# A change to a kernel

A Trainium2 kernel in Tile for eight cores. Each change is traced through the code before it is run; then its result is given, and at the end why.

## The inputs

From the reference program:

~~~python
D_MODEL = 1024
BATCH = 1
SEQ = 2048
DEPTH = 1
ATTN_HEADS = 8
HEAD_DIM = 64
ATTN_WIDTH = ATTN_HEADS * HEAD_DIM
GMLP_GROUPS = 4
GMLP_GROUP_DIM = 128
GMLP_WIDTH = GMLP_GROUPS * GMLP_GROUP_DIM
MIX_WIDTH = ATTN_WIDTH + GMLP_WIDTH
IN_WIDTH = 3 * ATTN_WIDTH + 2 * GMLP_WIDTH
CHUNK = 128
WINDOW_DILATIONS = ((128, 1), (512, 4), (2048, 16))
BLOCK = 128
D_FF = 4 * D_MODEL
EPS = 1e-6
kernel_name = "hybrid_dilated_attn_gmlp_block"
_first_inputs = setup_float32
_narrow_inputs = setup_float32
_drawn_inputs = setup_float32
def setup_float32(seed: int = 0) -> dict:
    key = jax.random.key(0)
    ks = jax.random.split(key, 16)
    f32 = jnp.float32
    def nrm(k, shape, scale):
        return jax.random.normal(k, shape, f32) * scale
    L = DEPTH
    return {
        "x": jax.random.normal(ks[0], (BATCH, SEQ, D_MODEL), f32),
        "norm1_g": 1.0 + nrm(ks[1], (L, D_MODEL), 0.02),
        "w_in": nrm(ks[2], (L, D_MODEL, IN_WIDTH), D_MODEL ** -0.5),
        "q_norm_g": 1.0 + nrm(ks[3], (L, HEAD_DIM), 0.02),
        "k_norm_g": 1.0 + nrm(ks[4], (L, HEAD_DIM), 0.02),
        "ln_v_g": 1.0 + nrm(ks[5], (L, GMLP_GROUPS, GMLP_GROUP_DIM), 0.02),
        "ln_v_b": nrm(ks[6], (L, GMLP_GROUPS, GMLP_GROUP_DIM), 0.02),
        "w_spatial": nrm(ks[7], (L, GMLP_GROUPS, CHUNK, CHUNK), CHUNK ** -0.5),
        "b_spatial": 1.0 + nrm(ks[8], (L, GMLP_GROUPS, CHUNK), 0.1),
        "attn_out_g": 1.0 + nrm(ks[9], (L, ATTN_WIDTH), 0.02),
        "gmlp_out_g": 1.0 + nrm(ks[10], (L, GMLP_WIDTH), 0.02),
        "w_out": nrm(ks[11], (L, MIX_WIDTH, D_MODEL), MIX_WIDTH ** -0.5),
        "norm2_g": 1.0 + nrm(ks[12], (L, D_MODEL), 0.02),
        "w_ff1": nrm(ks[13], (L, D_MODEL, D_FF), D_MODEL ** -0.5),
        "w_ff2": nrm(ks[14], (L, D_FF, D_MODEL), D_FF ** -0.5),
    }
def setup_float32(seed=0):
    import zlib
    import numpy as np
    out = dict(_first_inputs(seed))
    spreads = {}
    factors = {'q_norm_g': 4.551,
     'k_norm_g': 5.818,
     'ln_v_g': 8.0,
     'ln_v_b': 8.0,
     'attn_out_g': 5.419,
     'gmlp_out_g': 5.092,
     'norm2_g': 3.817}
    for name, (base, spread) in spreads.items():
        noise = np.random.default_rng([zlib.crc32(name.encode()), seed]).standard_normal(out[name].shape)
        drawn = base * np.exp(spread * noise) if base else spread * noise
        out[name] = __import__('jax').numpy.asarray(drawn.astype(out[name].dtype))
    for name, factor in factors.items():
        out[name] = (out[name] * factor).astype(out[name].dtype)
    return out
def setup_float32(seed=0):
    out = dict(_narrow_inputs(seed))
    wider = {'ln_v_g': 4.29, 'ln_v_b': 4.1, 'b_spatial': 3.53, 'attn_out_g': 3.97, 'gmlp_out_g': 3.99}
    for name, times in wider.items():
        mean = out[name].mean()
        out[name] = (mean + times * (out[name] - mean)).astype(out[name].dtype)
    return out
def setup_float32(seed=0):
    import zlib
    import numpy as np
    out = dict(_drawn_inputs(seed))
    spreads = {}
    factors = {}
    for name, (base, spread) in spreads.items():
        noise = np.random.default_rng([zlib.crc32(name.encode()), seed]).standard_normal(out[name].shape)
        drawn = base * np.exp(spread * noise) if base else spread * noise
        out[name] = __import__('jax').numpy.asarray(drawn.astype(out[name].dtype))
    for name, factor in factors.items():
        out[name] = (out[name] * factor).astype(out[name].dtype)
    return out
def setup_inputs():
    return {k: jnp.asarray(v).astype(jnp.bfloat16) for k, v in setup_float32(0).items()}
~~~

## The kernel

This version passes the check below.

~~~python
import numpy as np
import ml_dtypes
import concourse.bass as bass
from concourse import mybir
BF = mybir.dt.bfloat16
FH = mybir.dt.float16
F32 = mybir.dt.float32
ACT = mybir.ActivationFunctionType
ALU = mybir.AluOpType
E = mybir.EngineType
AX = mybir.AxisListType.X
EPS = 1e-6
LNEXP = "natural_log_exp_and_others"
NEG = -1e30
GROUPS = [list(range(8))]
def input_shard_spec():
    return {"x": (None, ("core_a", "core_b", "hbm"), None)}
def _mask_tables():
    p = np.arange(128)
    r, i = p // 32, p % 32
    t = 4 * i + r
    m = np.zeros((128, 2, 416), np.float32)
    kk = np.arange(160)
    d4 = (kk[None] >= i[:, None]) & (kk[None] <= i[:, None] + 128)
    k = np.arange(128)
    prev = k[None] >= t[:, None]
    diag = k[None] <= t[:, None]
    full = np.concatenate([d4, prev, diag], axis=1)
    m[:, 0] = np.where(full, 0.0, NEG)
    first = np.concatenate([d4, np.zeros_like(prev), diag], axis=1)
    m[:, 1] = np.where(first, 0.0, NEG)
    d16 = np.where(np.arange(32)[None] <= i[:, None], 0.0, NEG)
    q = np.arange(128)
    tri = np.concatenate([q[:, None] <= q[None], q[:, None] >= q[None]], axis=1)
    return m.reshape(128, 832), d16, np.where(tri, 0.0, NEG)
def _aug_tables():
    tok = np.arange(2048)
    c = (tok // 4) % 4
    onehot = (c[None] == np.arange(4)[:, None]).astype(np.float32)
    qp = (onehot * 32768.0).reshape(4, 16, 32, 4).transpose(0, 1, 3, 2).reshape(4, 2048)
    ka = np.where(onehot > 0, 0.0, -32768.0)
    return np.stack([qp, ka], axis=1)
def kernel(tc, ins, outs):
    nc = tc.nc
    out = outs[0]
    masks, mask16, tri = _mask_tables()
    aug = _aug_tables()
    pack = np.concatenate([np.eye(128), tri, mask16, masks], axis=1).astype(ml_dtypes.bfloat16)
    d_pack = nc.inline_tensor(pack, name="c_pack")
    d_identh = nc.inline_tensor(np.eye(128, dtype=np.float16), name="c_identh")
    d_aug = nc.inline_tensor(aug.astype(np.float16), name="c_aug")
    with (
        tc.sbuf_pool(name="w", bufs=1) as wp,
        tc.sbuf_pool(name="work", bufs=2) as kp,
        tc.psum_pool(name="ps", bufs=1) as ps,
        tc.manual_schedule(engines={E.PE, E.Activation, E.DVE, E.Pool, E.SP}),
    ):
        x = [wp.tile([128, 1024], BF, name=f"x{b}") for b in range(2)]
        for b in range(2):
            nc.sync.dma_start(x[b][:], ins["x"][0, 128 * b : 128 * b + 128, :])
        cst = wp.tile([128, 1248], BF, name="cst")
        identh = wp.tile([128, 128], FH, name="identh")
        rows = wp.tile([30, 128], BF, name="rows")
        nc.scalar.dma_start(cst[:], d_pack[:])
        nc.scalar.dma_start(identh[:], d_identh[:])
        ident, mT, mk16, mk = cst[:, 0:128], cst[:, 128:384], cst[:, 384:416], cst[:, 416:1248]
        nc.scalar.preload_act_table_set(LNEXP)
        w_in = ins["w_in"][0].rearrange("(c p) n -> p c n", p=128)
        win = {}
        for i in (0, 1, 2, 4, 3):
            win[i] = wp.tile([128, 8, 512], BF, name=f"win{i}", tag="w8", bufs=12)
            for h in range(2):
                nc.sync.dma_start(win[i][:, 4 * h : 4 * h + 4, :], w_in[:, 4 * h : 4 * h + 4, 512 * i : 512 * i + 512])
        eps = wp.tile([128, 1], F32, name="eps")
        nc.vector.memset(eps[:], EPS)
        ones = wp.tile([128, 1], BF, name="ones")
        nc.vector.memset(ones[:], 1.0)
        for name, at, n in (
            ("norm1_g", 0, 8), ("norm2_g", 8, 8), ("attn_out_g", 16, 4), ("gmlp_out_g", 20, 4),
        ):
            nc.gpsimd.dma_start(rows[at : at + n, :], ins[name][0].rearrange("(c p) -> c p", p=128))
        nc.gpsimd.dma_start(rows[24:28, :], ins["b_spatial"][0])
        for name, at in (("q_norm_g", 28), ("k_norm_g", 29)):
            nc.gpsimd.dma_start(
                rows[at : at + 1, :].rearrange("a (h d) -> a h d", h=2),
                ins[name][:, :].unsqueeze(1).to_broadcast([1, 2, 64]),
            )
        qT = wp.tile([128, 2048], FH, name="qT")
        qP = wp.tile([128, 2048], FH, name="qP")
        kT = wp.tile([128, 2048], FH, name="kT")
        kA = wp.tile([128, 2048], FH, name="kA")
        nc.gpsimd.memset(qP[64:128, :], 0.0)
        nc.gpsimd.memset(kA[64:128, :], 0.0)
        nc.gpsimd.dma_start(qP[64:68, :], d_aug[:, 0])
        nc.gpsimd.dma_start(kA[64:68, :], d_aug[:, 1])
        wsp = wp.tile([128, 4, 128], BF, name="wsp")
        nc.gpsimd.dma_start(wsp[:], ins["w_spatial"][0].rearrange("g t s -> t g s"))
        lng = wp.tile([128, 512], BF, name="lng")
        lnb = wp.tile([128, 512], BF, name="lnb")
        nc.gpsimd.dma_start(lng[:], ins["ln_v_g"][0].rearrange("g c -> (g c)").unsqueeze(0).to_broadcast([128, 512]))
        nc.gpsimd.dma_start(lnb[:], ins["ln_v_b"][0].rearrange("g c -> (g c)").unsqueeze(0).to_broadcast([128, 512]))
        nc.gpsimd.memset(qT[64:128, :], 0.0)
        nc.gpsimd.memset(kT[64:128, :], 0.0)
        nc.gpsimd.memset(kT[96:97, :], 64.0)
        V = wp.tile([128, 48, 128], BF, name="V")
        nc.gpsimd.affine_select(
            out=wsp[:], in_=wsp[:], pattern=[[0, 4], [-1, 128]], base=0, channel_multiplier=1,
            compare_op=ALU.is_ge, fill=0.0,
        )
        nc.gpsimd.memset(V[:, :, 64:128], 1.0)
        def rstd(dst, src, scale):
            nc.scalar.activation(dst, src, ACT.Ln, bias=eps[:], scale=scale)
            nc.scalar.activation(dst, dst, ACT.Exp, scale=-0.5)
        turn = [0]
        def pst(shape, dt, name):
            turn[0] += 1
            tag = ("t", "t", "p", "o")[turn[0] % 4]
            return ps.tile(shape, dt, name=name, tag=tag, bufs=2 if tag == "t" else 1)
        sends = [wp.tile([64, 8, 256], FH if i < 2 else BF, name=f"send{i}", tag="b4", bufs=7) for i in range(3)]
        hT = wp.tile([128, 8, 256], FH, name="hT", tag="b4", bufs=7)
        vT = wp.tile([64, 2048], BF, name="vT", tag="b4", bufs=7)
        s1 = [wp.tile([128, 1], F32, name=f"s1_{b}") for b in range(2)]
        hs = []
        for b in range(2):
            junk = kp.tile([128, 1024], BF, name="junk", bufs=1)
            nc.scalar.activation(junk[:], x[b][:], ACT.Square, accum_out=s1[b][:])
            rstd(s1[b][:], s1[b][:], 1.0 / 1024)
            h = kp.tile([128, 1024], FH, name="h")
            nc.vector.tensor_scalar(h[:], x[b][:], s1[b][:], None, op0=ALU.mult)
            hs.append(h)
        vec = wp.tile([128, 30], F32, name="vec")
        gq = wp.tile([128, 2], F32, name="gq")
        for b in range(2):
            for half in range(2):
                pt = pst([128, 4, 128], FH, "pt")
                for c in range(4):
                    cc = 4 * half + c
                    nc.tensor.transpose(pt[:, c, :], hs[b][:, 128 * cc : 128 * cc + 128], identh[:])
                if b == 0 and half == 0:
                    pv = ps.tile([128, 32], BF, name="pv", tag="big", bufs=2)
                    nc.tensor.transpose(pv[:, 0:30], rows[:], ident[0:30, 0:30])
                    nc.vector.tensor_copy(vec[:], pv[:, 0:30])
                    nc.vector.tensor_scalar(gq[:, 0:1], vec[:, 28:29], 0.125, None, op0=ALU.mult)
                    nc.vector.tensor_copy(gq[:, 1:2], vec[:, 29:30])
                for c in range(4):
                    cc = 4 * half + c
                    dst = hT[:, cc, 128 * b : 128 * b + 128]
                    if half:
                        nc.vector.tensor_scalar(dst, pt[:, c, :], vec[:, cc : cc + 1], None, op0=ALU.mult)
                    else:
                        nc.scalar.activation(dst, pt[:, c, :], ACT.Copy, scale=vec[:, cc : cc + 1])
        def project(i):
            pj = ps.tile([128, 2, 512], F32, name="big", bufs=2)
            for b in range(2):
                for c in range(8):
                    nc.tensor.matmul(
                        pj[:, b, :], lhsT=hT[:, c, 128 * b : 128 * b + 128], rhs=win[i][:, c, :],
                        start=c == 0, stop=c == 7,
                    )
            return pj
        def evacuate(i, pj):
            nats = []
            for b in range(2):
                nat = kp.tile([128, 512], FH if i < 2 else BF, name=f"nat{i}", tag="nat", bufs=4)
                if i < 2:
                    sq = kp.tile([128, 512], F32, name="sq", bufs=1)
                    nc.scalar.activation(sq[:], pj[:, b, :], ACT.Square)
                    ss = kp.tile([128, 8], F32, name="ss")
                    nc.vector.tensor_reduce(out=ss[:], in_=sq[:].rearrange("p (h d) -> p h d", h=8), op=ALU.add, axis=AX)
                    rstd(ss[:], ss[:], 1.0 / 64)
                    nc.vector.tensor_tensor(
                        out=nat[:].rearrange("p (h d) -> p h d", h=8),
                        in0=pj[:, b, :].rearrange("p (h d) -> p h d", h=8),
                        in1=ss[:].unsqueeze(2).to_broadcast([128, 8, 64]), op=ALU.mult,
                    )
                elif b == 0:
                    nc.scalar.activation(nat[:], pj[:, b, :], ACT.Copy)
                else:
                    nc.vector.tensor_copy(nat[:], pj[:, b, :])
                nats.append(nat)
            return nats
        def flip(i, nats):
            for b in range(2):
                pt = pst([128, 4, 128], FH if i < 2 else BF, "pt")
                for j in range(4):
                    nc.tensor.transpose(pt[:, j, :], nats[b][:, 128 * j : 128 * j + 128], identh[:] if i < 2 else ident)
                for e in range(2):
                    src = pt[64 * e : 64 * e + 64, :, :]
                    dst = sends[i][:, e::2, 128 * b : 128 * b + 128]
                    if i < 2:
                        sc = gq[64 * e : 64 * e + 64, i : i + 1]
                        if b == 0:
                            nc.vector.tensor_scalar(dst, src, sc, None, op0=ALU.mult)
                        else:
                            nc.scalar.activation(dst, src, ACT.Copy, scale=sc)
                    elif b == 0:
                        nc.vector.tensor_copy(dst, src)
                    else:
                        nc.scalar.copy(dst, src)
        recvs = [qT[0:64, :], kT[0:64, :], vT[:, :]]
        with tc.collective(replica_groups=GROUPS, shared_outs=[qT[:], kT[:], vT[:]], sems=3) as cc:
            incs = []
            def send(i):
                dst = recvs[i].rearrange("p (r f) -> p r f", r=8)
                incs.append(cc.remote_dma_broadcast_einops(
                    dst, sends[i][:], remote_sem=cc.sems[i], rearrange="R P S F -> S P R F",
                ))
            nq = evacuate(0, project(0))
            nk = evacuate(1, project(1))
            flip(0, nq)
            send(0)
            nv = evacuate(2, project(2))
            flip(1, nk)
            send(1)
            pg = project(4)
            flip(2, nv)
            send(2)
            pw = pst([128, 4, 128], BF, "pw")
            for g in range(4):
                nc.tensor.transpose(pw[:, g, :], wsp[:, g, :], ident)
            wsT = wp.tile([128, 4, 128], BF, name="wsT")
            nc.vector.tensor_copy(wsT[:], pw[:])
            pu = project(3)
            gg = wp.tile([128, 2, 512], F32, name="gg", tag="b4", bufs=7)
            uu = wp.tile([128, 2, 512], BF, name="uu")
            for b in range(2):
                nc.scalar.activation(gg[:, b, :], pg[:, b, :], ACT.Gelu_apprx_tanh)
            for b in range(2):
                nc.scalar.activation(uu[:, b, :], pu[:, b, :], ACT.Gelu_apprx_tanh)
            nc.scalar.preload_act_table_set(LNEXP)
            for i in range(3):
                cc.wait_inc(cc.sems[i], incs[i], acquire=[recvs[i]])
        wo = [wp.tile([128, 4, 1024], BF, name=f"wout{i}", tag="w8", bufs=12) for i in range(2)]
        nc.gpsimd.tensor_copy(wo[1][0:1, 0, 0:1], vT[0:1, 0:1])
        w_out = ins["w_out"][0].rearrange("(c p) n -> p c n", p=128)
        for h in (2, 3, 0, 1):
            nc.sync.dma_start(wo[h // 2][:, 2 * (h % 2) : 2 * (h % 2) + 2, :], w_out[:, 2 * h : 2 * h + 2, :])
        w1 = []
        w_ff1 = ins["w_ff1"][0].rearrange("(c p) n -> p c n", p=128)
        def load_w1(i, after=None):
            w1.append(wp.tile([128, 8, 512], BF, name=f"w1_{i}", tag="w8", bufs=12))
            if after is not None:
                nc.gpsimd.tensor_copy(w1[i][0:1, 0, 0:1], after)
            for h in range(2):
                nc.sync.dma_start(w1[i][:, 4 * h : 4 * h + 4, :], w_ff1[:, 4 * h : 4 * h + 4, 512 * i : 512 * i + 512])
        for i in range(5):
            load_w1(i)
        mF = wp.tile([128, 4, 256], BF, name="mF")
        for b in range(2):
            st = kp.tile([128, 4, 6], F32, name="st")
            mv = kp.tile([128, 4, 2], F32, name="mv")
            for g in range(4):
                nc.vector.bn_stats(st[:, g, :], gg[:, b, 128 * g : 128 * g + 128])
            for g in range(4):
                nc.vector.bn_aggr(mv[:, g, :], st[:, g, :])
            rs = kp.tile([128, 4], F32, name="rs")
            rstd(rs[:], mv[:, :, 1], 1.0)
            gn = kp.tile([128, 512], BF, name="gn")
            for g in range(4):
                nc.vector.tensor_scalar(
                    gn[:, 128 * g : 128 * g + 128], gg[:, b, 128 * g : 128 * g + 128],
                    mv[:, g, 0:1], rs[:, g : g + 1], op0=ALU.subtract, op1=ALU.mult,
                )
            nc.vector.tensor_tensor(out=gn[:], in0=gn[:], in1=lng[:], op=ALU.mult)
            nc.vector.tensor_tensor(out=gn[:], in0=gn[:], in1=lnb[:], op=ALU.add)
            pz = pst([128, 4, 128], F32, "pz")
            for g in range(4):
                nc.tensor.matmul(pz[:, g, :], lhsT=wsT[:, g, :], rhs=gn[:, 128 * g : 128 * g + 128], start=True, stop=True)
            m = kp.tile([128, 512], BF, name="m")
            for g in range(4):
                nc.vector.scalar_tensor_tensor(
                    out=m[:, 128 * g : 128 * g + 128], in0=pz[:, g, :], scalar=vec[:, 24 + g : 25 + g],
                    in1=uu[:, b, 128 * g : 128 * g + 128], op0=ALU.add, op1=ALU.mult,
                )
            junk = kp.tile([128, 1024], BF, name="junk", bufs=1)
            sm = kp.tile([128, 1], F32, name="sm")
            nc.scalar.activation(junk[:, 0:512], m[:], ACT.Square, accum_out=sm[:])
            rstd(sm[:], sm[:], 1.0 / 512)
            nc.vector.tensor_scalar(m[:], m[:], sm[:], None, op0=ALU.mult)
            pt = pst([128, 4, 128], BF, "pt")
            for g in range(4):
                nc.tensor.transpose(pt[:, g, :], m[:, 128 * g : 128 * g + 128], ident)
            nc.vector.tensor_copy(mF[:, :, 128 * b : 128 * b + 128], pt[:])
        def copy_chunk(s):
            nc.gpsimd.tensor_copy(kA[0:64, 512 * s : 512 * s + 512], kT[0:64, 512 * s : 512 * s + 512])
            nc.vector.tensor_copy(
                qP[0:64, 512 * s : 512 * s + 512].rearrange("p (b r i) -> p b r i", r=4, i=32),
                qT[0:64, 512 * s : 512 * s + 512].rearrange("p (b i r) -> p b r i", r=4, i=32),
            )
        def v_kind(kind):
            pvv = pst([128, 16, 64], BF, "pvv")
            for n in range(16):
                if kind == 0:
                    src = vT[:, 128 * n : 128 * n + 128]
                elif kind == 1:
                    r, s = n // 4, n % 4
                    src = vT[:, 512 * s + r : 512 * s + r + 509 : 4]
                else:
                    src = vT[:, n : n + 2033 : 16]
                nc.tensor.transpose(pvv[:, n, :], src, ident[0:64, 0:64])
            nc.scalar.copy(V[:, 16 * kind : 16 * kind + 16, 0:64], pvv[:])
        aT = wp.tile([64, 2048], BF, name="aT", tag="b4", bufs=7)
        negM = wp.tile([128, 16], BF, name="negM")
        perm = ident.rearrange("p (r i) -> p i r", r=4)
        def scores(b):
            S = ps.tile([128, 1024], F32, name="big", bufs=2)
            k0 = 128 if b >= 4 else 32 * b
            lo = 128 - k0
            variant = 416 if b == 0 else 0
            n16 = 32 * (b + 1)
            nc.tensor.matmul(
                S[:, 96 + lo : 512], lhsT=ident, rhs=mk[:, variant + lo : variant + 416],
                start=True, stop=False, skip_group_check=True,
            )
            nc.tensor.matmul(
                S[:, 512 + n16 - 32 : 512 + n16], lhsT=ident, rhs=mk16,
                start=True, stop=False, skip_group_check=True,
            )
            qn = qP[:, 128 * b : 128 * b + 128]
            if b == 0:
                nc.tensor.matmul(S[:, 384:512], lhsT=qn, rhs=kT[:, 0:128], start=False, stop=False, skip_group_check=True)
            else:
                nc.tensor.matmul(S[:, 256:512], lhsT=qn, rhs=kT[:, 128 * b - 128 : 128 * b + 128], start=False, stop=False, skip_group_check=True)
            for r in range(4):
                q4 = qP[:, 128 * b + 32 * r : 128 * b + 32 * r + 32]
                t0 = 128 * b - 4 * k0 + r
                nc.tensor.matmul(
                    S[32 * r : 32 * r + 32, 96 + lo : 256], lhsT=q4, rhs=kT[:, t0 : t0 + 4 * (k0 + 31) + 1 : 4],
                    start=False, stop=True, skip_group_check=True, tile_position=(0, 32 * r),
                )
            for r in range(4):
                q4 = qP[:, 128 * b + 32 * r : 128 * b + 32 * r + 32]
                nc.tensor.matmul(
                    S[32 * r : 32 * r + 32, 512 : 512 + n16], lhsT=q4, rhs=kA[:, r : r + 4 * (n16 - 1) + 1 : 4],
                    start=False, stop=True, skip_group_check=True, tile_position=(0, 32 * r),
                )
            nc.vector.tensor_reduce(out=negM[:, b : b + 1], in_=S[:, 96 + lo : 512 + n16], op=ALU.max, axis=AX, negate=True)
        def max_row(s):
            pr = ps.tile([128, 512], F32, name="p", bufs=1)
            for j in range(4):
                nc.tensor.matmul(
                    pr[96:97, 128 * j : 128 * j + 128].rearrange("p (i r) -> p i r", r=4),
                    lhsT=negM[:, 4 * s + j : 4 * s + j + 1], rhs=perm, start=True, stop=True, tile_position=(0, 96),
                )
            nc.scalar.activation(qT[96:97, 512 * s : 512 * s + 512], pr[96:97, :], ACT.Copy, scale=1.0 / 64)
        def probs(s, kind):
            st_ = ps.tile([128, 512], F32, name="t", bufs=2)
            c0 = 128 if s == 0 and kind == 1 else 0
            if kind < 4:
                h0 = 128 * (kind % 2)
                mrhs = mT[:, h0 : h0 + 128].unsqueeze(1).to_broadcast([128, (512 - c0) // 128, 128])
            else:
                mrhs = mT[:, 32 * s : 32 * s + 32].unsqueeze(1).to_broadcast([128, 16, 32])
            kw = dict(start=False, stop=True, skip_group_check=True)
            nc.tensor.matmul(st_[:, c0:512], lhsT=ident, rhs=mrhs, start=True, stop=False, skip_group_check=True)
            if kind < 2:
                for j in range(c0 // 128, 4):
                    b = 4 * s + j
                    kb = b - kind
                    nc.tensor.matmul(st_[:, 128 * j : 128 * j + 128], lhsT=kT[:, 128 * kb : 128 * kb + 128], rhs=qT[:, 128 * b : 128 * b + 128], **kw)
            elif kind < 4:
                for r in range(4):
                    qs, ks = 512 * s + r, 512 * (s - (kind - 2)) + r
                    nc.tensor.matmul(st_[:, 128 * r : 128 * r + 128], lhsT=kT[:, ks : ks + 509 : 4], rhs=qT[:, qs : qs + 509 : 4], **kw)
            else:
                for r in range(16):
                    qs = 512 * s + r
                    nc.tensor.matmul(st_[:, 32 * r : 32 * r + 32], lhsT=kT[:, r : r + 2033 : 16], rhs=qT[:, qs : qs + 497 : 16], **kw)
            P = kp.tile([128, 512], BF, name=f"P{kind}")
            nc.scalar.activation(P[:, c0:512], st_[:, c0:512], ACT.Exp)
            return P
        def mix(s, kind, P, O):
            kw = dict(stop=kind == 4, skip_group_check=True)
            if kind < 2:
                for j in range(4):
                    kb = 4 * s + j - kind
                    if kb >= 0:
                        nc.tensor.matmul(O[:, 128 * j : 128 * j + 128], lhsT=V[:, kb, :], rhs=P[:, 128 * j : 128 * j + 128], start=kind == 0 and j == 0, **kw)
            elif kind < 4:
                for r in range(4):
                    nc.tensor.matmul(O[:, r : r + 509 : 4], lhsT=V[:, 16 + 4 * r + s - (kind - 2), :], rhs=P[:, 128 * r : 128 * r + 128], start=False, **kw)
            else:
                for r in range(16):
                    nc.tensor.matmul(O[:, r : r + 497 : 16], lhsT=V[:, 32 + r, :], rhs=P[:, 32 * r : 32 * r + 32], start=False, **kw)
        copy_chunk(0)
        for b in range(4):
            scores(b)
        for kind in range(3):
            v_kind(kind)
        for s in range(4):
            max_row(s)
            if s < 3:
                copy_chunk(s + 1)
            kinds = [k for k in range(5) if not (s == 0 and k == 3)]
            O = ps.tile([128, 512], F32, name="o", bufs=1)
            pend = []
            for n, kind in enumerate(kinds):
                pend.append((kind, probs(s, kind)))
                if s < 3 and n < 4:
                    scores(4 * s + 4 + n)
                if len(pend) > 1:
                    mix(s, *pend.pop(0), O)
            mix(s, *pend.pop(0), O)
            rec = kp.tile([64, 512], F32, name="rec", bufs=1)
            nc.scalar.activation(rec[:], O[64:128, :], ACT.Ln)
            nc.scalar.activation(rec[:], rec[:], ACT.Exp, scale=-1.0)
            nc.vector.tensor_tensor(out=aT[:, 512 * s : 512 * s + 512], in0=O[0:64, :], in1=rec[:], op=ALU.mult)
        for c in (4, 5, 6, 7, 0, 1, 2, 3):
            nc.gpsimd.tensor_scalar(wo[c // 4][:, c % 4, :], wo[c // 4][:, c % 4, :], vec[:, 16 + c : 17 + c], 1.0, op0=ALU.mult, op1=ALU.mult)
        x1 = [wp.tile([128, 1024], F32, name=f"x1_{b}") for b in range(2)]
        aR = wp.tile([64, 8, 256], BF, name="aR", tag="b4", bufs=7)
        with tc.collective(replica_groups=GROUPS, shared_outs=[aR[:]], sems=1) as cc:
            inc = cc.remote_dma_broadcast_einops(
                aR[:], aT[:].rearrange("p (s f) -> p s f", s=8), remote_sem=cc.sems[0], rearrange="R P S F -> S P R F",
            )
            for b in range(2):
                po = ps.tile([128, 1024], F32, name="big", bufs=2)
                for d in range(2):
                    for c in range(4):
                        nc.tensor.matmul(po[:, 512 * d : 512 * d + 512], lhsT=mF[:, c, 128 * b : 128 * b + 128], rhs=wo[1][:, c, 512 * d : 512 * d + 512], start=c == 0, stop=c == 3)
                nc.vector.tensor_tensor(out=x1[b][:], in0=po[:], in1=x[b][:], op=ALU.add)
            cc.wait_inc(cc.sems[0], inc, acquire=[aR[:]])
        aF = wp.tile([128, 4, 256], BF, name="aF")
        nc.vector.tensor_copy(aF[0:64], aR[:, 0::2, :])
        nc.vector.tensor_copy(aF[64:128], aR[:, 1::2, :])
        w2 = ins["w_ff2"][0].rearrange("(c p) n -> p c n", p=128)
        for i in range(5, 8):
            load_w1(i, aR[0:1, 0, 0:1] if i == 5 else None)
        w2t = []
        for i in range(8):
            t = wp.tile([128, 4, 1024], BF, name=f"w2_{i}", tag="w8", bufs=12)
            for h in range(2):
                nc.sync.dma_start(t[:, 2 * h : 2 * h + 2, :], w2[:, 4 * i + 2 * h : 4 * i + 2 * h + 2, :])
            w2t.append(t)
        asq = kp.tile([128, 4, 256], BF, name="asq", tag="junk", bufs=1)
        nc.scalar.activation(asq[:], aF[:], ACT.Square)
        pq = ps.tile([128, 2], F32, name="p", bufs=1)
        for b in range(2):
            for c in range(4):
                nc.tensor.matmul(pq[:, b : b + 1], lhsT=asq[:, c, 128 * b : 128 * b + 128], rhs=ones[:], start=c == 0, stop=c == 3)
        ra = wp.tile([128, 2], F32, name="ra")
        rstd(ra[:], pq[:], 1.0 / 512)
        x2 = wp.tile([128, 2, 1024], BF, name="x2", tag="b4", bufs=7)
        x2T = wp.tile([128, 8, 256], BF, name="x2T", tag="b4", bufs=7)
        r2 = wp.tile([128, 2], F32, name="r2")
        for b in range(2):
            po = ps.tile([128, 1024], F32, name="big", bufs=2)
            for d in range(2):
                for c in range(4):
                    nc.tensor.matmul(po[:, 512 * d : 512 * d + 512], lhsT=aF[:, c, 128 * b : 128 * b + 128], rhs=wo[0][:, c, 512 * d : 512 * d + 512], start=c == 0, stop=c == 3)
            nc.vector.scalar_tensor_tensor(out=x2[:, b, :], in0=po[:], scalar=ra[:, b : b + 1], in1=x1[b][:], op0=ALU.mult, op1=ALU.add)
        for b in range(2):
            for half in range(2):
                pt = pst([128, 4, 128], BF, "pt")
                for c in range(4):
                    cc = 4 * half + c
                    nc.tensor.transpose(pt[:, c, :], x2[:, b, 128 * cc : 128 * cc + 128], ident)
                for c in range(4):
                    cc = 4 * half + c
                    dst = x2T[:, cc, 128 * b : 128 * b + 128]
                    if half:
                        nc.vector.tensor_scalar(dst, pt[:, c, :], vec[:, 8 + cc : 9 + cc], None, op0=ALU.mult)
                    else:
                        nc.scalar.activation(dst, pt[:, c, :], ACT.Copy, scale=vec[:, 8 + cc : 9 + cc])
        for b in range(2):
            junk = kp.tile([128, 1024], BF, name="junk", bufs=1)
            nc.scalar.activation(junk[:], x2[:, b, :], ACT.Square, accum_out=r2[:, b : b + 1])
        nc.vector.tensor_scalar(r2[:], r2[:], 1.0 / 1024, EPS, op0=ALU.mult, op1=ALU.add)
        nc.vector.reciprocal(r2[:], r2[:])
        fT = [wp.tile([128, 8, 256], BF, name=f"fT{i}", tag="b4", bufs=7) for i in range(4)]
        for i in range(8):
            pf = ps.tile([128, 4, 256], F32, name="big", bufs=2)
            for j in range(4):
                for c in range(8):
                    nc.tensor.matmul(pf[:, j, :], lhsT=w1[i][:, c, 128 * j : 128 * j + 128], rhs=x2T[:, c, :], start=c == 0, stop=c == 7)
            for hh in range(2):
                rl = kp.tile([128, 2, 256], BF, name="rl")
                nc.scalar.activation(rl[:], pf[:, 2 * hh : 2 * hh + 2, :], ACT.Relu)
                nc.vector.tensor_tensor(out=fT[i // 2][:, 4 * (i % 2) + 2 * hh : 4 * (i % 2) + 2 * hh + 2, :], in0=pf[:, 2 * hh : 2 * hh + 2, :], in1=rl[:], op=ALU.mult)
        og = out[0].rearrange("(r b p) d -> b p r d", b=2, p=128)
        pieces = [(b, 512 * d, 512) for b in range(2) for d in range(2)]
        res = [kp.tile([128, 512], BF, name=f"res{n}", tag=f"P{n}") for n in range(4)]
        gat = [wp.tile([128, 8, 512], BF, name=f"gat{n}", tag="w8", bufs=12) for n in range(4)]
        with tc.collective(replica_groups=GROUPS, shared_outs=[g[:] for g in gat], sems=4) as cc:
            for n, (b, d0, w) in enumerate(pieces):
                po = ps.tile([128, 512], F32, name="t", bufs=2)
                for c in range(32):
                    nc.tensor.matmul(po[:], lhsT=fT[c // 8][:, c % 8, 128 * b : 128 * b + 128], rhs=w2t[c // 4][:, c % 4, d0 : d0 + w], start=c == 0, stop=c == 31)
                nc.vector.scalar_tensor_tensor(out=res[n][:], in0=po[:], scalar=r2[:, b : b + 1], in1=x2[:, b, d0 : d0 + w], op0=ALU.mult, op1=ALU.add)
                inc = cc.remote_dma_broadcast_einops(gat[n][:], res[n][:], remote_sem=cc.sems[n], repeat="R p f -> S p R f")
                cc.wait_inc(cc.sems[n], inc, acquire=[gat[n][:]])
                nc.sync.dma_start(og[b][:, :, d0 : d0 + w], gat[n][:])
~~~

## The check

Each version is built for the chip and then run in the instruction-level simulator with its race detector on. The run must end, and the outputs must be finite and agree with the reference within bounds. A version can fail by a data race, a semaphore race, a deadlock, NaN or inf, wrong values, a read of memory that it has not written, or a refusal by the build. The simulator fills memory that was never written with NaN and refuses most reads of bytes that still belong to an earlier tile. Tile gives a tile its slot at its first write; tiles of one tag take their slots in the order in which the code first writes them, while other ready work may be reordered; a deadlock over slots is found when the kernel is built.

## Change 1, to the kernel above

~~~diff
--- before.py
+++ after.py
@@ -19,27 +19,28 @@
     p = np.arange(128)
     r, i = p // 32, p % 32
     t = 4 * i + r
-    m = np.zeros((128, 2, 416), np.float32)
-    kk = np.arange(160)
-    d4 = (kk[None] >= i[:, None]) & (kk[None] <= i[:, None] + 128)
+    kk = np.arange(32)
+    left = kk[None] >= i[:, None]
+    right = kk[None] <= i[:, None]
     k = np.arange(128)
     prev = k[None] >= t[:, None]
     diag = k[None] <= t[:, None]
-    full = np.concatenate([d4, prev, diag], axis=1)
-    m[:, 0] = np.where(full, 0.0, NEG)
-    first = np.concatenate([d4, np.zeros_like(prev), diag], axis=1)
-    m[:, 1] = np.where(first, 0.0, NEG)
-    d16 = np.where(np.arange(32)[None] <= i[:, None], 0.0, NEG)
+    none = np.zeros_like(prev)
+    m = np.concatenate([left, right, prev, diag, right, none, diag], axis=1)
+    jj = np.arange(32) % 8
+    d16 = jj[None] <= i[:, None] // 4
+    m, d16 = np.where(m, 0.0, NEG), np.where(d16, 0.0, NEG)
     q = np.arange(128)
     tri = np.concatenate([q[:, None] <= q[None], q[:, None] >= q[None]], axis=1)
-    return m.reshape(128, 832), d16, np.where(tri, 0.0, NEG)
+    return m, d16, np.where(tri, 0.0, NEG)
 def _aug_tables():
     tok = np.arange(2048)
     c = (tok // 4) % 4
     onehot = (c[None] == np.arange(4)[:, None]).astype(np.float32)
     qp = (onehot * 32768.0).reshape(4, 16, 32, 4).transpose(0, 1, 3, 2).reshape(4, 2048)
-    ka = np.where(onehot > 0, 0.0, -32768.0)
-    return np.stack([qp, ka], axis=1)
+    res = np.arange(2048) // 128
+    kd = np.where(res[None] // 4 == np.arange(4)[:, None], 0.0, -32768.0)
+    return np.stack([qp, kd], axis=1)
 def kernel(tc, ins, outs):
     nc = tc.nc
     out = outs[0]
@@ -58,12 +59,23 @@
         x = [wp.tile([128, 1024], BF, name=f"x{b}") for b in range(2)]
         for b in range(2):
             nc.sync.dma_start(x[b][:], ins["x"][0, 128 * b : 128 * b + 128, :])
-        cst = wp.tile([128, 1248], BF, name="cst")
+        cst = wp.tile([128, 1024], BF, name="cst")
         identh = wp.tile([128, 128], FH, name="identh")
         rows = wp.tile([30, 128], BF, name="rows")
+        nc.scalar.dma_start(identh[:], d_identh[:])
+        nc.scalar.dma_start(rows[0:8, :], ins["norm1_g"][0].rearrange("(c p) -> c p", p=128))
+        for eng, name, at, n in (
+            (nc.gpsimd, "norm2_g", 8, 8), (nc.gpsimd, "attn_out_g", 16, 4), (nc.scalar, "gmlp_out_g", 20, 4),
+        ):
+            eng.dma_start(rows[at : at + n, :], ins[name][0].rearrange("(c p) -> c p", p=128))
+        nc.gpsimd.dma_start(rows[24:28, :], ins["b_spatial"][0])
+        for eng, name, at in ((nc.scalar, "q_norm_g", 28), (nc.gpsimd, "k_norm_g", 29)):
+            eng.dma_start(
+                rows[at : at + 1, :].rearrange("a (h d) -> a h d", h=2),
+                ins[name][:, :].unsqueeze(1).to_broadcast([1, 2, 64]),
+            )
         nc.scalar.dma_start(cst[:], d_pack[:])
-        nc.scalar.dma_start(identh[:], d_identh[:])
-        ident, mT, mk16, mk = cst[:, 0:128], cst[:, 128:384], cst[:, 384:416], cst[:, 416:1248]
+        ident, mT, mk16, mk = cst[:, 0:128], cst[:, 128:384], cst[:, 384:416], cst[:, 416:1024]
         nc.scalar.preload_act_table_set(LNEXP)
         w_in = ins["w_in"][0].rearrange("(c p) n -> p c n", p=128)
         win = {}
@@ -75,24 +87,14 @@
         nc.vector.memset(eps[:], EPS)
         ones = wp.tile([128, 1], BF, name="ones")
         nc.vector.memset(ones[:], 1.0)
-        for name, at, n in (
-            ("norm1_g", 0, 8), ("norm2_g", 8, 8), ("attn_out_g", 16, 4), ("gmlp_out_g", 20, 4),
-        ):
-            nc.gpsimd.dma_start(rows[at : at + n, :], ins[name][0].rearrange("(c p) -> c p", p=128))
-        nc.gpsimd.dma_start(rows[24:28, :], ins["b_spatial"][0])
-        for name, at in (("q_norm_g", 28), ("k_norm_g", 29)):
-            nc.gpsimd.dma_start(
-                rows[at : at + 1, :].rearrange("a (h d) -> a h d", h=2),
-                ins[name][:, :].unsqueeze(1).to_broadcast([1, 2, 64]),
-            )
         qT = wp.tile([128, 2048], FH, name="qT")
         qP = wp.tile([128, 2048], FH, name="qP")
         kT = wp.tile([128, 2048], FH, name="kT")
-        kA = wp.tile([128, 2048], FH, name="kA")
+        kD = wp.tile([128, 2048], FH, name="kD")
         nc.gpsimd.memset(qP[64:128, :], 0.0)
-        nc.gpsimd.memset(kA[64:128, :], 0.0)
+        nc.gpsimd.memset(kD[64:128, :], 0.0)
         nc.gpsimd.dma_start(qP[64:68, :], d_aug[:, 0])
-        nc.gpsimd.dma_start(kA[64:68, :], d_aug[:, 1])
+        nc.gpsimd.dma_start(kD[64:68, :], d_aug[:, 1])
         wsp = wp.tile([128, 4, 128], BF, name="wsp")
         nc.gpsimd.dma_start(wsp[:], ins["w_spatial"][0].rearrange("g t s -> t g s"))
         lng = wp.tile([128, 512], BF, name="lng")
@@ -102,6 +104,7 @@
         nc.gpsimd.memset(qT[64:128, :], 0.0)
         nc.gpsimd.memset(kT[64:128, :], 0.0)
         nc.gpsimd.memset(kT[96:97, :], 64.0)
+        nc.gpsimd.memset(kD[96:97, :], 64.0)
         V = wp.tile([128, 48, 128], BF, name="V")
         nc.gpsimd.affine_select(
             out=wsp[:], in_=wsp[:], pattern=[[0, 4], [-1, 128]], base=0, channel_multiplier=1,
@@ -246,43 +249,61 @@
         for i in range(5):
             load_w1(i)
         mF = wp.tile([128, 4, 256], BF, name="mF")
-        for b in range(2):
-            st = kp.tile([128, 4, 6], F32, name="st")
-            mv = kp.tile([128, 4, 2], F32, name="mv")
-            for g in range(4):
-                nc.vector.bn_stats(st[:, g, :], gg[:, b, 128 * g : 128 * g + 128])
-            for g in range(4):
-                nc.vector.bn_aggr(mv[:, g, :], st[:, g, :])
-            rs = kp.tile([128, 4], F32, name="rs")
-            rstd(rs[:], mv[:, :, 1], 1.0)
-            gn = kp.tile([128, 512], BF, name="gn")
-            for g in range(4):
-                nc.vector.tensor_scalar(
-                    gn[:, 128 * g : 128 * g + 128], gg[:, b, 128 * g : 128 * g + 128],
-                    mv[:, g, 0:1], rs[:, g : g + 1], op0=ALU.subtract, op1=ALU.mult,
-                )
-            nc.vector.tensor_tensor(out=gn[:], in0=gn[:], in1=lng[:], op=ALU.mult)
-            nc.vector.tensor_tensor(out=gn[:], in0=gn[:], in1=lnb[:], op=ALU.add)
-            pz = pst([128, 4, 128], F32, "pz")
-            for g in range(4):
-                nc.tensor.matmul(pz[:, g, :], lhsT=wsT[:, g, :], rhs=gn[:, 128 * g : 128 * g + 128], start=True, stop=True)
-            m = kp.tile([128, 512], BF, name="m")
-            for g in range(4):
-                nc.vector.scalar_tensor_tensor(
-                    out=m[:, 128 * g : 128 * g + 128], in0=pz[:, g, :], scalar=vec[:, 24 + g : 25 + g],
-                    in1=uu[:, b, 128 * g : 128 * g + 128], op0=ALU.add, op1=ALU.mult,
-                )
-            junk = kp.tile([128, 1024], BF, name="junk", bufs=1)
-            sm = kp.tile([128, 1], F32, name="sm")
-            nc.scalar.activation(junk[:, 0:512], m[:], ACT.Square, accum_out=sm[:])
-            rstd(sm[:], sm[:], 1.0 / 512)
-            nc.vector.tensor_scalar(m[:], m[:], sm[:], None, op0=ALU.mult)
-            pt = pst([128, 4, 128], BF, "pt")
-            for g in range(4):
-                nc.tensor.transpose(pt[:, g, :], m[:, 128 * g : 128 * g + 128], ident)
-            nc.vector.tensor_copy(mF[:, :, 128 * b : 128 * b + 128], pt[:])
+        def gated():
+            st = [kp.tile([128, 4, 6], F32, name="st") for b in range(2)]
+            mv = [kp.tile([128, 4, 2], F32, name="mv") for b in range(2)]
+            rs = [kp.tile([128, 4], F32, name="rs") for b in range(2)]
+            sm = [kp.tile([128, 1], F32, name="sm") for b in range(2)]
+            gn = [kp.tile([128, 512], BF, name="gn") for b in range(2)]
+            m = [kp.tile([128, 512], BF, name="m") for b in range(2)]
+            for b in range(2):
+                for g in range(4):
+                    nc.vector.bn_stats(st[b][:, g, :], gg[:, b, 128 * g : 128 * g + 128])
+                for g in range(4):
+                    nc.vector.bn_aggr(mv[b][:, g, :], st[b][:, g, :])
+                yield
+                rstd(rs[b][:], mv[b][:, :, 1], 1.0)
+            yield
+            for b in range(2):
+                for g in range(4):
+                    nc.vector.tensor_scalar(
+                        gn[b][:, 128 * g : 128 * g + 128], gg[:, b, 128 * g : 128 * g + 128],
+                        mv[b][:, g, 0:1], rs[b][:, g : g + 1], op0=ALU.subtract, op1=ALU.mult,
+                    )
+                nc.gpsimd.tensor_tensor(out=gn[b][:], in0=gn[b][:], in1=lng[:], op=ALU.mult)
+                nc.gpsimd.tensor_tensor(out=gn[b][:], in0=gn[b][:], in1=lnb[:], op=ALU.add)
+                yield
+            yield
+            for b in range(2):
+                pz = ps.tile([128, 4, 128], F32, name="pz", tag="p", bufs=1)
+                for g in range(4):
+                    nc.tensor.matmul(pz[:, g, :], lhsT=wsT[:, g, :], rhs=gn[b][:, 128 * g : 128 * g + 128], start=True, stop=True)
+                for g in range(4):
+                    nc.vector.scalar_tensor_tensor(
+                        out=m[b][:, 128 * g : 128 * g + 128], in0=pz[:, g, :], scalar=vec[:, 24 + g : 25 + g],
+                        in1=uu[:, b, 128 * g : 128 * g + 128], op0=ALU.add, op1=ALU.mult,
+                    )
+                yield
+            for b in range(2):
+                junk = kp.tile([128, 1024], BF, name="junk", bufs=1)
+                nc.scalar.activation(junk[:, 0:512], m[b][:], ACT.Square, accum_out=sm[b][:])
+                rstd(sm[b][:], sm[b][:], 1.0 / 512)
+                yield
+            for b in range(2):
+                nc.gpsimd.tensor_scalar(m[b][:], m[b][:], sm[b][:], 1.0, op0=ALU.mult, op1=ALU.mult)
+            yield
+            yield
+            for b in range(2):
+                pt = ps.tile([128, 4, 128], BF, name="pt", tag="p", bufs=1)
+                for g in range(4):
+                    nc.tensor.transpose(pt[:, g, :], m[b][:, 128 * g : 128 * g + 128], ident)
+                nc.scalar.copy(mF[:, :, 128 * b : 128 * b + 128], pt[:])
+                yield
         def copy_chunk(s):
-            nc.gpsimd.tensor_copy(kA[0:64, 512 * s : 512 * s + 512], kT[0:64, 512 * s : 512 * s + 512])
+            nc.gpsimd.tensor_copy(
+                kD[0:64, :].rearrange("p (r j) -> p r j", j=128)[:, :, 32 * s : 32 * s + 32],
+                kT[0:64, 512 * s : 512 * s + 512].rearrange("p (j r) -> p r j", r=16),
+            )
             nc.vector.tensor_copy(
                 qP[0:64, 512 * s : 512 * s + 512].rearrange("p (b r i) -> p b r i", r=4, i=32),
                 qT[0:64, 512 * s : 512 * s + 512].rearrange("p (b i r) -> p b r i", r=4, i=32),
@@ -306,16 +327,16 @@
             S = ps.tile([128, 1024], F32, name="big", bufs=2)
             k0 = 128 if b >= 4 else 32 * b
             lo = 128 - k0
-            variant = 416 if b == 0 else 0
+            variant = 320 if b == 0 else 32
             n16 = 32 * (b + 1)
+            kw = dict(stop=False, skip_group_check=True)
+            nc.tensor.matmul(S[:, 224:512], lhsT=ident, rhs=mk[:, variant : variant + 288], start=True, **kw)
             nc.tensor.matmul(
-                S[:, 96 + lo : 512], lhsT=ident, rhs=mk[:, variant + lo : variant + 416],
-                start=True, stop=False, skip_group_check=True,
+                S[:, 512 : 512 + n16].rearrange("p (c j) -> p c j", c=4)[:, :, 8 * b : 8 * b + 8], lhsT=ident,
+                rhs=mk16.rearrange("p (c j) -> p c j", c=4), start=True, **kw,
             )
-            nc.tensor.matmul(
-                S[:, 512 + n16 - 32 : 512 + n16], lhsT=ident, rhs=mk16,
-                start=True, stop=False, skip_group_check=True,
-            )
+            if b >= 4:
+                nc.tensor.matmul(S[:, 96:128], lhsT=ident, rhs=mk[:, 0:32], start=False, **kw)
             qn = qP[:, 128 * b : 128 * b + 128]
             if b == 0:
                 nc.tensor.matmul(S[:, 384:512], lhsT=qn, rhs=kT[:, 0:128], start=False, stop=False, skip_group_check=True)
@@ -331,7 +352,7 @@
             for r in range(4):
                 q4 = qP[:, 128 * b + 32 * r : 128 * b + 32 * r + 32]
                 nc.tensor.matmul(
-                    S[32 * r : 32 * r + 32, 512 : 512 + n16], lhsT=q4, rhs=kA[:, r : r + 4 * (n16 - 1) + 1 : 4],
+                    S[32 * r : 32 * r + 32, 512 : 512 + n16], lhsT=q4, rhs=kD[:, :].rearrange("p (c r j) -> p r c j", c=4, r=4)[:, r, :, 0 : 8 * (b + 1)],
                     start=False, stop=True, skip_group_check=True, tile_position=(0, 32 * r),
                 )
             nc.vector.tensor_reduce(out=negM[:, b : b + 1], in_=S[:, 96 + lo : 512 + n16], op=ALU.max, axis=AX, negate=True)
@@ -346,13 +367,10 @@
         def probs(s, kind):
             st_ = ps.tile([128, 512], F32, name="t", bufs=2)
             c0 = 128 if s == 0 and kind == 1 else 0
-            if kind < 4:
-                h0 = 128 * (kind % 2)
-                mrhs = mT[:, h0 : h0 + 128].unsqueeze(1).to_broadcast([128, (512 - c0) // 128, 128])
-            else:
+            kw = dict(start=kind < 4, stop=True, skip_group_check=True)
+            if kind == 4:
                 mrhs = mT[:, 32 * s : 32 * s + 32].unsqueeze(1).to_broadcast([128, 16, 32])
-            kw = dict(start=False, stop=True, skip_group_check=True)
-            nc.tensor.matmul(st_[:, c0:512], lhsT=ident, rhs=mrhs, start=True, stop=False, skip_group_check=True)
+                nc.tensor.matmul(st_[:], lhsT=ident, rhs=mrhs, start=True, stop=False, skip_group_check=True)
             if kind < 2:
                 for j in range(c0 // 128, 4):
                     b = 4 * s + j
@@ -365,9 +383,18 @@
             else:
                 for r in range(16):
                     qs = 512 * s + r
-                    nc.tensor.matmul(st_[:, 32 * r : 32 * r + 32], lhsT=kT[:, r : r + 2033 : 16], rhs=qT[:, qs : qs + 497 : 16], **kw)
-            P = kp.tile([128, 512], BF, name=f"P{kind}")
-            nc.scalar.activation(P[:, c0:512], st_[:, c0:512], ACT.Exp)
+                    nc.tensor.matmul(st_[:, 32 * r : 32 * r + 32], lhsT=kD[:, 128 * r : 128 * r + 128], rhs=qT[:, qs : qs + 497 : 16], **kw)
+            P = kp.tile([128, 512], BF, name=f"P{kind}", tag="P", bufs=4)
+            src = st_
+            if kind < 4:
+                h0 = 128 * (kind % 2)
+                src = kp.tile([128, 512], F32, name="src", bufs=3)
+                nc.vector.tensor_tensor(
+                    out=src[:, c0:512].rearrange("p (j q) -> p j q", q=128),
+                    in0=st_[:, c0:512].rearrange("p (j q) -> p j q", q=128),
+                    in1=mT[:, h0 : h0 + 128].unsqueeze(1).to_broadcast([128, (512 - c0) // 128, 128]), op=ALU.add,
+                )
+            nc.scalar.activation(P[:, c0:512], src[:, c0:512], ACT.Exp)
             return P
         def mix(s, kind, P, O):
             kw = dict(stop=kind == 4, skip_group_check=True)
@@ -382,9 +409,11 @@
             else:
                 for r in range(16):
                     nc.tensor.matmul(O[:, r : r + 497 : 16], lhsT=V[:, 32 + r, :], rhs=P[:, 32 * r : 32 * r + 32], start=False, **kw)
+        side = gated()
         copy_chunk(0)
         for b in range(4):
             scores(b)
+            next(side, None)
         for kind in range(3):
             v_kind(kind)
         for s in range(4):
@@ -398,6 +427,7 @@
                 pend.append((kind, probs(s, kind)))
                 if s < 3 and n < 4:
                     scores(4 * s + 4 + n)
+                next(side, None)
                 if len(pend) > 1:
                     mix(s, *pend.pop(0), O)
             mix(s, *pend.pop(0), O)
@@ -405,6 +435,8 @@
             nc.scalar.activation(rec[:], O[64:128, :], ACT.Ln)
             nc.scalar.activation(rec[:], rec[:], ACT.Exp, scale=-1.0)
             nc.vector.tensor_tensor(out=aT[:, 512 * s : 512 * s + 512], in0=O[0:64, :], in1=rec[:], op=ALU.mult)
+        for _ in side:
+            pass
         for c in (4, 5, 6, 7, 0, 1, 2, 3):
             nc.gpsimd.tensor_scalar(wo[c // 4][:, c % 4, :], wo[c // 4][:, c % 4, :], vec[:, 16 + c : 17 + c], 1.0, op0=ALU.mult, op1=ALU.mult)
         x1 = [wp.tile([128, 1024], F32, name=f"x1_{b}") for b in range(2)]
@@ -479,7 +511,7 @@
                 nc.vector.tensor_tensor(out=fT[i // 2][:, 4 * (i % 2) + 2 * hh : 4 * (i % 2) + 2 * hh + 2, :], in0=pf[:, 2 * hh : 2 * hh + 2, :], in1=rl[:], op=ALU.mult)
         og = out[0].rearrange("(r b p) d -> b p r d", b=2, p=128)
         pieces = [(b, 512 * d, 512) for b in range(2) for d in range(2)]
-        res = [kp.tile([128, 512], BF, name=f"res{n}", tag=f"P{n}") for n in range(4)]
+        res = [kp.tile([128, 512], BF, name=f"res{n}", tag="P", bufs=4) for n in range(4)]
         gat = [wp.tile([128, 8, 512], BF, name=f"gat{n}", tag="w8", bufs=12) for n in range(4)]
         with tc.collective(replica_groups=GROUPS, shared_outs=[g[:] for g in gat], sems=4) as cc:
             for n, (b, d0, w) in enumerate(pieces):
~~~

### Trace

1. Hunks in the order of the diff.
 - `_mask_tables`: `m` becomes seven blocks and `d16` is keyed by `% 8`.
 - `_aug_tables`: the second table is indexed by residue column.
 - `cst` shrinks to 1024 columns; the `rows` DMAs move and are split over two queues.
 - `kA` becomes `kD`; its rows 64:128 get a memset, rows 64:68 a DMA, and row 96 a memset of 64.
 - The gMLP block becomes the generator `gated()`, with PSUM tag "p", Pool work, and `pz`/`pt` off `pst`.
 - `copy_chunk` writes `kD` in residue-major order.
 - `scores`: masks over columns 224:512, 96:128 and the diagonal of bank 1; `kD` read through a 4-D view.
 - `probs`: the mask is added on DVE for kinds 0 to 3 through `src` (3 slots); kind 4 takes `lhsT=kD[...]`; P has one tag with 4 slots.
 - `next(side, None)` calls, a final drain of `side`, and `res` on tag "P".

2. Mask widths. The blocks are left 0:32, right 32:64, prev 64:192, diag 192:320, right 320:352, none 352:480, diag 480:608. The pack is 128 + 256 + 32 + 608 = 1024, which equals `cst`. `variant` 32 with 288 columns gives right, prev, diag for S columns 224:256, 256:384, 384:512. `variant` 320 gives right, none, diag, and ends at 608. Both fit.

3. Does dropping the mask over S columns 128:224 leave stale sums there? `S[:, 224:512]` with `start=True` writes all four quadrants. The Trainium skill's PSUM page says such a matmul clears the bits of the whole 2 KiB bank on those quadrants. Column block 96:128 for b >= 4 then overwrites, and the d4 matmuls with `start=False` overwrite 128:224 and accumulate on masked columns. For b = 1 the d4 range is 192:256; key index kk is at least 96 there, so the left mask is never needed. For b = 0 the range is 224:256. The reduce starts at 96 + lo, so it reads only written columns. This closes.

4. Bank 1. For b = 0, n16 = 32 and the 3-D view covers all 32 columns. For b = 5, n16 = 192, each c has 48 columns, and 40:48 carry the mask. The start clears the bank, and the four row-group matmuls cover all n16 columns. The `kD` view has column 512c + 128r + j, which is residue 4c + r and token 16j + 4c + r. With j < 8(b+1) that is every token below 128(b+1) congruent to r mod 4. A query 4i + r has c = i % 4 and local j limit i // 4, which is what `d16` and the new `kd` say. A 2-D output with a 3-D moving operand has equal counts, 4 * 8(b+1) = n16, as with the old broadcast `mrhs`. This closes.

5. Who writes `kD` rows 0:64 before `scores` reads them? `copy_chunk(s)` writes, for each of 16 residues, j = 32s to 32s+31, from `kT` tokens 512s to 512s+511. `scores(b)` with b = 3 reads j < 32, and `copy_chunk(0)` stands before. `scores(4)` to `scores(7)` read j < 64 at most, after `copy_chunk(1)`. `scores(15)` reads j < 128, after `copy_chunk(3)` issued at s = 2. `scores` is covered.

6. Who writes the bytes that the new kind 4 operand reads? The line is `lhsT=kD[:, 128 * r : 128 * r + 128]`, all 128 j of residue r on every trip. At s = 0 the code has issued `copy_chunk(0)` before the loop and `copy_chunk(s + 1)` = `copy_chunk(1)` at the loop top. Those give j 0:64 of each residue.
 `kinds` for s = 0 is 0, 1, 2, 4, so `probs(0, 4)` is reached with j 64:128 of rows 0:64 missing. The other writers of `kD` are `memset(kD[64:128, :])`, the DMA into `kD[64:68, :]` and `memset(kD[96:97, :])`; none touches rows 0:64.
 `copy_chunk(2)` and `copy_chunk(3)` come at s = 1 and s = 2, later in program order, so dependency tracking makes them wait for this read rather than precede it.

7. Could another name or a mask rescue those bytes? The former operand was `kT[:, r : r + 2033 : 16]`, complete after the collective's `wait_inc`; there the causal mask hid future keys. Now the future keys are unwritten SBUF. The tile has its own tag in the `bufs=1` pool, so its bytes at that point are the NaN fill. The matmul's output partitions 64:128 become NaN; adding -1e30 from `mrhs` does not change that; Exp keeps NaN (the ScalarE page gives NaN to NaN for exp); and `mix` contracts P over all 128 partitions, so O's columns would all be NaN. The read is therefore real and its contents matter. At s = 1, j 96:128 is still missing; only s = 2 and 3 read a full `kD`.

8. `gated()` and the PSUM tags. Removing four `pst` calls moves `turn` by 4, which is 0 mod 4, so later tags are unchanged. `pz` and `pt` take "p" and are written and read inside one `next`, so the slot is releasable before the following `max_row`. The generator yields 14 times and the loops call `next` more than 14 times, so `mF` is complete before the output projection. Pool operands `gn`, `lng`, `lnb`, `m`, `sm` are all SBUF; PSUM is read only by DVE and ScalarE. No cycle appears.

9. DVE mask add. Each piece in `st_` has `start=True` and nothing accumulates, so clearing the bits of neighbours is harmless. `tensor_tensor` takes one PSUM input, which the PSUM page allows. The range starts at `c0` = 128 for s = 0, kind 1, matching both write and read. `src` with 3 slots and P with 4 suit a `pend` of two. Per partition, P falls from 10 KiB to 4 KiB and `src` adds 6 KiB, while `cst` gives back 448 bytes.

10. `kD` constant rows. In kind 4, `qT` rows 64:68 are zero, so the -32768 entries add 0; row 96 holds 64 against the maximum row, as in `kT`. In `scores`, `qP` row 96 is zero. These rows are sound, and the split `rows` DMAs cover all of 0:30.

11. Ranking. Only step 6 gives a fault, and it is certain on every schedule: the first trip of kind 4 reads `kD` rows 0:64, j 64:128, before any write. NaN in O and then in the output is the consequence of that read, so E is the near alternative label. The forecast is a failure by a read of memory never written.

Verdict before the run: it reads memory that it has not written, or goes out of bounds (chance of passing: 3 in 100).

### Result

The version read memory that it had not written, or went out of bounds.

~~~text
concourse.bass_interp.WorkerFailure: Worker process crashed during simulation: 1 (exit code 1), 2 (exit code 1), 3 (exit code 1), 4 (exit code 1), 5 (exit code 1), 6 (exit code 1), 7 (exit code 1), 8 (exit code 1)
Worker 1 raised RuntimeError: Attempt to read data for sbuf tensor kD_144 (id: 21) accessed memory that's partially uninitialized
(The other workers' errors are in this exception's `raised`, and on stderr.)
~~~

## Trying a fix

Step 6 found this fault: `kD_144` in the message is `kD`, whose rows 0:64, j 64:128 are unwritten when `probs(0, 4)` reads them. Step 7 rules out rescue by the mask; finite bytes there would suffice. Zeroing all of `kD` keeps the packed operand and covers s = 1.

~~~diff
--- before.py
+++ after.py
@@ -93,5 +93,5 @@
         kD = wp.tile([128, 2048], FH, name="kD")
         nc.gpsimd.memset(qP[64:128, :], 0.0)
-        nc.gpsimd.memset(kD[64:128, :], 0.0)
+        nc.gpsimd.memset(kD[:], 0.0)
         nc.gpsimd.dma_start(qP[64:68, :], d_aug[:, 0])
         nc.gpsimd.dma_start(kD[64:68, :], d_aug[:, 1])
~~~

Every byte of `kD` is now written before the first read. A future key contributes zero, the finite row 96 term remains, and the -1e30 mask makes Exp give zero, so `mix` is unaffected. The later constant writes and `copy_chunk` follow the memset through tracked dependencies. No tile or slot is added. The remaining risk is a fault behind this one, in `gated()`, the shared P slots or the residue masks; their recount in the trace looks sound. Chance of passing: 88 in 100.

The patched version passed the check.

The run confirms that defined bytes in `kD` close the fault and shows none behind it; the patched version was not run on a chip. The patch cures the fault: future keys now meet zeros under the mask. The packed operand and chunked copies stay; the price is a memset that also covers rows 0:64, before the first copy. Restoring the `kT` operand in kind 4 would also mend it, but would give up that part of the change.

## Why change 1 failed

The deciding rule is the check's: memory must be written before it is read, whatever a mask later does to the result. Before the change the kind 4 operand came from `kT`, which `acquire=` on the collective's wait completed for every later read, so the mask only had to hide finite keys.

On a chip (not run) the matmul would take leftover SBUF bytes for keys that are in the future. The added -1e30 hides finite leftovers, but a leftover NaN or infinity would reach P and then O, because `mix` contracts all 128 partitions. The outcome depends on those bytes, which the code does not settle.

The trace in hindsight. The forecast of the failure was right; step 6 decided it. The result confirms the unwritten read rather than NaN as the first report. The patched version passed with the chunk order unchanged, so defined contents were all that the masked columns lacked.

To carry over. When an operand moves from a buffer filled at once to a copy filled in chunks, compare the columns each read covers, masked ones included, with what has been written before each trip, by the chunks or by a fill such as the memset.
